# A change to a kernel

A Trainium2 kernel in raw Bass. Each change is traced through the code before it is run; then its result is given, and at the end why.

## The inputs

From the reference program:

~~~python
D_MODEL = 1024
BATCH = 1
SEQ = 2048
DEPTH = 1
ATT_HEADS = 8
ATT_KV_HEADS = 2
HEAD_DIM = 64
ATT_WIDTH = ATT_HEADS * HEAD_DIM
KV_WIDTH = ATT_KV_HEADS * HEAD_DIM
IDX_HEADS = 8
IDX_DIM = 64
TOPK_MAX = 256
Q_BLOCK = 128
ROPE_THETA = 500000.0
ROPE_FRACTION = 4
HG_HEADS = 4
HG_KDIM = 128
HG_VDIM = 128
HG_FWIDTH = HG_HEADS * HG_KDIM
HG_WIDTH = HG_HEADS * HG_VDIM
CHUNK = 64
MIX_WIDTH = ATT_WIDTH + HG_WIDTH
D_FF = ((-(-8 * D_MODEL // 3) + 255) // 256) * 256
NORM_EPS = 1e-6
IN_SPLITS = (ATT_WIDTH, KV_WIDTH, KV_WIDTH, IDX_HEADS * IDX_DIM, IDX_DIM, IDX_HEADS,
             HG_FWIDTH, HG_FWIDTH, HG_WIDTH, HG_WIDTH)
IN_WIDTH = sum(IN_SPLITS)
kernel_name = "hymba_dsa_hgrn2_sandwich_layer"
_drawn_inputs = setup_inputs
def setup_inputs(seed: int = 0) -> dict:
    key = jax.random.key(seed)
    ks = jax.random.split(key, 13)
    f32 = jnp.float32
    def w(k, shape, fan_in):
        return jax.random.normal(k, shape, f32) * (fan_in ** -0.5)
    def gain(k, shape):
        return 1.0 + 0.02 * jax.random.normal(k, shape, f32)
    return {
        "x": jax.random.normal(ks[0], (BATCH, SEQ, D_MODEL), f32),
        "norm_pre_mix": gain(ks[1], (DEPTH, D_MODEL)),
        "w_in": w(ks[2], (DEPTH, D_MODEL, IN_WIDTH), D_MODEL),
        "w_out": w(ks[3], (DEPTH, MIX_WIDTH, D_MODEL), MIX_WIDTH),
        "norm_post_mix": gain(ks[4], (DEPTH, D_MODEL)),
        "hg_lower_bound": jax.random.normal(ks[5], (DEPTH + 1, HG_FWIDTH), f32),
        "hg_out_norm": gain(ks[6], (DEPTH, HG_WIDTH)),
        "norm_pre_ffn": gain(ks[7], (DEPTH, D_MODEL)),
        "w_gate": w(ks[8], (DEPTH, D_MODEL, D_FF), D_MODEL),
        "w_up": w(ks[9], (DEPTH, D_MODEL, D_FF), D_MODEL),
        "w_down": w(ks[10], (DEPTH, D_FF, D_MODEL), D_FF),
        "norm_post_ffn": gain(ks[11], (DEPTH, D_MODEL)),
    }
def setup_inputs(seed=0):
    import zlib
    import numpy as np
    out = dict(_drawn_inputs(seed))
    spreads = {}
    factors = {'norm_post_mix': 3.496,
     'hg_out_norm': 3.459,
     'norm_pre_ffn': 3.443,
     'norm_post_ffn': 4.894}
    for name, (base, spread) in spreads.items():
        noise = np.random.default_rng([zlib.crc32(name.encode()), seed]).standard_normal(out[name].shape)
        drawn = base * np.exp(spread * noise) if base else spread * noise
        out[name] = __import__('jax').numpy.asarray(drawn.astype(out[name].dtype))
    for name, factor in factors.items():
        out[name] = (out[name] * factor).astype(out[name].dtype)
    return out
~~~

## The kernel

This version passes the check below. Parts that the changes do not touch are left out, as marked.

~~~python
from contextlib import ExitStack
import numpy as np
import concourse.bass as bass
from concourse import mybir
F32 = mybir.dt.float32
F32R = mybir.dt.float32r
BF16 = mybir.dt.bfloat16
ALU = mybir.AluOpType
ACT = mybir.ActivationFunctionType
AX_X = mybir.AxisListType.X
P = 128
T, D = 2048, 1024
NB = T // P
KD = D // P
HEADS, KV, HD = 8, 2, 64
# ... lines 16 to 18 left out
HG, HK = 4, 128
# ... lines 20 to 33 left out
LEVELS = (64, 32, 16, 8, 4, 2, 1)
NM = len(LEVELS) + 1
# ... lines 36 to 38 left out
def shape_constants():
    t = np.arange(P)
    ident = np.eye(P, dtype=np.float32)
    sums = np.zeros((P, NM + 1, P), np.float32)
    pick = np.zeros((P, NM, P), np.float32)
# ... lines 44 to 48 left out
    sums[:, NM - 1] = u <= tt
    sums[:, NM] = u > tt
    pick[:, NM - 1] = u == tt
# ... lines 52 to 58 left out
def project_phase(nc, a, proj_d):
    with ExitStack() as ctx:
        def sb(name, shape, dt=F32):
            return ctx.enter_context(nc.sbuf_tensor(name, shape, dt))
        def sem(name):
            return ctx.enter_context(nc.semaphore(name))
# ... lines 65 to 78 left out
        ps = ctx.enter_context(nc.psum_tensor("ps_proj", [P, 8, 512], F32))
# ... lines 80 to 129 left out
        def _(pool):
            nc.gpsimd.memset(mhalf[:], -0.5).then_inc(pool_step, 1)
            pool.wait_ge(pool_step, 1)
            for i in range(NB):
                s = slice(i % 2, i % 2 + 1)
                pool.wait_ge(ss_ready, i + 1)
                nc.gpsimd.tensor_scalar(var[:, s], ss[:, s], 1.0 / D, EPS, ALU.mult, ALU.add).then_inc(pool_step, 1)
# ... lines 137 to 187 left out
        def _(dve):
# ... lines 189 to 194 left out
            def split_lo(i):
                for k in range(2):
                    dve.wait_ge(h_hi_ready, 2 * i + k + 1)
                    to = slice(4 * k, 4 * k + 4), slice(i * P, (i + 1) * P)
                    nc.vector.tensor_tensor(h_lo[:, to[0], to[1]],
                                            ps[:, (2 * i + k) % 4, :].rearrange("p (k t) -> p k t", k=4),
                                            h_hi[:, to[0], to[1]].bitcast(F32),
# ... lines 202 to 217 left out
        def _(pe):
            pe.wait_ge(const_in, 32)
            def turn(i):
                pe.wait_ge(xn_ready, i + 1)
                for k in range(2):
# ... lines 223 to 225 left out
                    for q in range(4):
                        last = nc.tensor.transpose(ps[:, n % 4, q * P:(q + 1) * P],
                                                   xt[:, i % 3, (4 * k + q) * P:(4 * k + q + 1) * P], ident[:])
                    last.then_inc(xT_ready, 1)
            def product(i, u, bank):
                tok, out = slice(i * P, (i + 1) * P), ps[:, bank, 0:CW]
                for k in range(KD):
                    nc.tensor.matmul(out, h_hi[:, k, tok], w_hi[:, u, k, :], start=(k == 0), stop=False)
                    nc.tensor.matmul(out, h_hi[:, k, tok], w_lo[:, u, k, :], start=False, stop=False)
                    last = nc.tensor.matmul(out, h_lo[:, k, tok], w_hi[:, u, k, :], start=False,
                                            stop=(k == KD - 1))
                last.then_inc(tile_done, 1)
# ... lines 238 to 257 left out
def mix_phase(nc, a, proj_d, mix_d):
    NK = lambda b: (b + 1) * P
    NCH = lambda b: -(-NK(b) // 512)
    pairs_of = lambda b: -(-NK(b) // 1024)
# ... lines 262 to 264 left out
    with ExitStack() as ctx:
# ... lines 266 to 269 left out
        def sem(name):
            return ctx.enter_context(nc.semaphore("m_" + name))
        ident = sb("ident_m", [P, P])
        sums = sb("sums", [P, NM + 1, P], F32R)
        pick = sb("pick", [P, NM, P])
# ... lines 275 to 322 left out
        decay = sb("decay", [P, 2, NM, P])
        qe = sb("qe", [P, 2, NM, P])
        ke = sb("ke", [P, 2, NM - 1, P])
        am = sb("am", [P, 2, NM, P])
# ... lines 327 to 337 left out
        SC = psum("SC", [P, 512])
# ... lines 339 to 342 left out
        pool_step, dve_step, act_step = sem("pool_step"), sem("dve_step"), sem("act_step")
        bounds_step = sem("bounds_step")
        lb_ready = sem("lb_ready")
        rows_ready = sem("rows_ready")
        sb_full, sb_free = sem("sb_full"), sem("sb_free")
        hi_out = sem("hi_out")
        doubled = {"q": sem("q_doubled"), "qi": sem("qi_doubled")}
        sums_ready = sem("sums_ready")
        sa_full = sem("sa_full")
        sa_free_act, sa_free_dve = sem("sa_free_act"), sem("sa_free_dve")
        rel_read = sem("rel_read")
        bias_ready = sem("bias_ready")
        mid_ready, counted = sem("mid_ready"), sem("counted")
        left_ready, left_max = sem("left_ready"), sem("left_max")
        nmx_ready, prob_ready = sem("nmx_ready"), sem("prob_ready")
        pv_done = sem("pv_done")
        sig_ready = sem("sig_ready")
        hq_ready, hk_ready, gg_ready = sem("hq_ready"), sem("hk_ready"), sem("gg_ready")
        logf_ready = sem("logf_ready")
# ... lines 362 to 367 stand in the diff
        stored = sem("stored")
        use, reader, sb_use, pt_order, idx_order, hi_order = {}, [], {}, {}, {}, {}
        def enter(key, who):
            use[key] = len(reader)
            reader.append(who)
        def enter_split(key):
            hi_order[key] = len(hi_order)
            enter(key, "dve")
        def openings(b):
            return ([("keys", 0)] if b == 0 else []) + ([("qi", b + 1)] if 2 <= b + 1 < NB else []) + \
                [("q", b)] + ([("keys", b + 1)] if b + 1 < NB else [])
        def enter_idx(b, chunks):
            for c in chunks:
                for h in range(IH):
                    idx_order[b, c, h] = len(idx_order)
                    enter(("idx", b, c, h), "act")
        def enter_scores(b, h):
            for p in range(pairs_of(b)):
                enter(("att", b, h, p), "dve")
        for key in openings(0):
# ... lines 388 to 402 stand in the diff
                else:
                    enter(("kv", b), "dve")
                    for key in openings(b + 1) if b + 1 < NB else []:
                        enter_split(key)
            for h in range(HEADS):
                for c in range(NCH(b)):
                    sb_use["pT", b, h, c] = len(sb_use)
                    pt_order[b, h, c] = len(pt_order)
        def pair(key):
            return SA[:, use[key] % 2, :]
        def bank(key):
            return SBk[:, sb_use[key] % 2, :]
        def wait_pair_read(eng, n):
            done = reader[:n + 1].count(reader[n])
            eng.wait_ge(sa_free_act if reader[n] == "act" else sa_free_dve, done)
        def wait_pair_free(eng, key):
            if use[key] >= 2:
                wait_pair_read(eng, use[key] - 2)
        def wait_pair_full(eng, key):
            eng.wait_ge(sa_full, use[key] + 1)
# ... lines 423 to 425 left out
        def linker(eng, step):
            count = [0]
            def link(ins):
                count[0] += 1
                ins.then_inc(step, 1)
                eng.wait_ge(step, count[0])
            return link
# ... lines 433 to 436 left out
        def _(sp):
            sp.dma_start(ident[:], a["c_ident"]).then_inc(const_in, 16)
            sp.dma_start(prob[:, 0, 0:(NM + 1) * P].rearrange("p (m t) -> p m t", t=P), a["c_sums"])\
              .then_inc(const_in, 16)
            for to, name in ((pick, "c_pick"), (causal, "c_causal"), (rope, "c_rope")):
                sp.dma_start(to[:], a[name]).then_inc(const_in, 16)
# ... lines 443 to 449 left out
            def load_hgrn(b):
                if b >= 2:
                    sp.wait_ge(ho_done, HG * (b - 1))
# ... lines 453 to 471 left out
        def _(pool):
            g = nc.gpsimd
            link = linker(pool, pool_step)
            link(g.memset(mhalf[:], -0.5))
# ... lines 476 to 478 left out
            def prep(b):
                pool.wait_ge(row_in[b % 2], 16 * (b // 2 + 1))
                r = row[:, b % 2, :]
                for c0, n_heads in ((Q0, HEADS + KV), (QI0, IH + 1)):
# ... lines 483 to 486 left out
                    for n, (xx, cs) in enumerate(((x1, cos), (x2, sin), (x2, cos), (x1, sin))):
                        last = g.tensor_tensor(rt[:, n, 0:n_heads, :], xx, cs, ALU.mult)
                    link(last)
                    g.tensor_tensor(x1, rt[:, 0, 0:n_heads, :], rt[:, 1, 0:n_heads, :], ALU.subtract)
                    link(g.tensor_tensor(x2, rt[:, 2, 0:n_heads, :], rt[:, 3, 0:n_heads, :], ALU.add))
                if b >= 4:
                    pool.wait_ge(rel_read, idx_order[b - 2, pairs_of(b - 2) - 1, IH - 1] + 1)
# ... lines 494 to 496 left out
            def gates(b):
# ... lines 498 to 503 left out
                link(g.tensor_tensor(fg[:], sig[:, 1, :], lb[:, 1, :], ALU.mult))
                g.tensor_tensor(hk[:], lb[:, 1, :], fg[:], ALU.subtract)
                link(g.tensor_tensor(hq[:], r[:, HQ0:HQ0 + 512], sig[:, 0, :], ALU.mult))
                g.tensor_tensor(fg[:], lb[:, 0, :], fg[:], ALU.add).then_inc(hk_ready, 1)
                g.tensor_tensor(hq[:], r[:, HQ0:HQ0 + 512], hq[:], ALU.add).then_inc(hq_ready, 1)
            def log_low(b):
                pool.wait_ge(fg_hi_ready, b + 1)
                g.tensor_tensor(fg_lo[:], fg[:], fg_hi[:].bitcast(F32), ALU.subtract).then_inc(fg_lo_ready, 1)
            def tail_keys(b):
                wait_pair_read(pool, use["tail", b])
                g.tensor_tensor(khat[:], khat[:], hk[:], ALU.mult).then_inc(khat_ready, 1)
            def output_gate(b):
                z = row[:, b % 2, HG0:HG0 + 512]
                if b >= 1:
                    pool.wait_ge(hg_half, b)
                link(g.tensor_tensor(gg[:], z, sig[:, 2, :], ALU.mult))
                link(g.tensor_tensor(gg[:], gg[:], z, ALU.add))
                g.tensor_tensor(gg[:], gg[:], g_hg[:], ALU.mult).then_inc(gg_ready, 1)
            def level_keys(b, h):
                n = HG * b + h
                wait_pair_read(pool, use["decay", b, h])
                if n >= 2:
# ... lines 526 to 531 stand in the diff
                    pool.wait_ge(hg_half, b)
                link(g.tensor_scalar(hvar[:], hss[:], 1.0 / HK, EPS, ALU.mult, ALU.add))
                g.tensor_tensor(hrstd[:], hvar[:], mhalf[:], ALU.pow).then_inc(hrstd_ready, 1)
            prep(0)
            prep(1)
            gates(0)
            link(g.tensor_scalar(g_hg[:], g_hg[:], 0.5, None, ALU.mult))
            log_low(0)
            for b in range(NB):
                tail_keys(b)
                level_keys(b, 0)
# ... lines 543 to 553 stand in the diff
                if b + 1 < NB:
                    log_low(b + 1)
                norm(b)
        @block.scalar
        def _(act):
            s = nc.scalar
            act.wait_ge(bounds_step, 1)
            s.activation(lb[:], lb[:], ACT.Exp).then_inc(bounds_step, 1)
            act.wait_ge(const_in, 8 * 16)
            s.activation(sums[:], prob[:, 0, 0:(NM + 1) * P].rearrange("p (m t) -> p m t", t=P), ACT.Copy)\
             .then_inc(sums_ready, 1)
            def high(key):
                what, b = key
                wait_pair_full(act, key)
                if what == "keys":
                    s.activation(KT[0:HD, :, b * P:(b + 1) * P], heads(pair(key)[0:HD, 0:3 * P], 3), ACT.Copy)\
                     .then_inc(hi_out, 1)
                else:
                    to = qT if what == "q" else qiT
                    s.activation(to[HD:P, 0], heads(pair(key)[0:HD], 8), ACT.Copy)
                    s.activation(to[0:HD, 0], heads(pair(key)[0:HD], 8), ACT.Copy)\
                     .then_inc(hi_out, 1)
            def idx(b):
                for c in range(pairs_of(b)):
                    if c == 1:
                        opening(b - 1)
# ... lines 580 to 587 left out
            def double(b):
                for key in openings(b):
                    if key[0] != "keys":
                        to = qT if key[0] == "q" else qiT
                        wait_pair_read(act, use[key])
                        s.activation(to[HD:P, 1], to[0:HD, 1].bitcast(F32), ACT.Copy).then_inc(doubled[key[0]], 1)
# ... lines 594 to 610 left out
            def opening(b):
                wait_pair_full(act, ("hqk", b))
                s.activation(hqT[:], heads(pair(("hqk", b))[:, 0:512]), ACT.Copy, scale=0.5)
                s.activation(hkT[:], heads(pair(("hqk", b))[:, 512:1024]), ACT.Copy).then_inc(sa_free_act, 1)
                wait_pair_full(act, ("tail", b))
                s.activation(khat[:], pair(("tail", b))[:, 0:512], ACT.Exp).then_inc(sa_free_act, 1)
            def decays(b, h):
# ... lines 618 to 622 left out
                s.activation(decay[:, h % 2], heads(pair(("decay", b, h)), NM), ACT.Exp).then_inc(sa_free_act, 1)
            def squares(b):
                act.wait_ge(ho_done, HG * (b + 1))
# ... lines 626 to 629 left out
                for h in range(HG):
                    last = s.activation(osq[:, h, :], osb[:, h, :], ACT.Square, accum_out=hss[:, h:h + 1])
                last.then_inc(hss_ready, 1)
            def softmax(b, h):
                act.wait_ge(nmx_ready, HEADS * b + h + 1)
                pr = prob[:, h % 2, 0:NK(b)]
                s.activation(pr, pr, ACT.Exp, bias=nmx[:, h:h + 1], scale=SM_SCALE,
                             accum_out=den[:, h:h + 1]).then_inc(prob_ready, 1)
            def turned_probs(b, h):
                for c in range(NCH(b)):
                    key = ("pT", b, h, c)
                    w = min(512, NK(b) - 512 * c)
                    m = pt_order[b, h, c]
                    act.wait_ge(sb_full, sb_use[key] + 1)
                    if m >= 2:
                        act.wait_ge(pv_done, m - 1)
                    s.activation(pT[:, m % 2, 0:w], bank(key)[:, 0:w], ACT.Copy).then_inc(sb_free, 1)
            for key in openings(0):
                high(key)
            double(0)
# ... lines 650 to 659 stand in the diff
                    turned_probs(b, 2 * g)
                    softmax(b, 2 * g + 1)
                    count(b + 1, 3 * g)
                    if g + 1 < HG:
                        decays(b, g + 1)
                    if g == 2 and b + 1 < NB:
                        gates(b + 1)
                    if g == 3 and b + 1 < NB:
                        log_gates(b + 1)
                        for key in openings(b + 1):
                            high(key)
                    turned_probs(b, 2 * g + 1)
                    count(b + 1, 3 * g + 1)
                    if g + 1 < HG:
                        softmax(b, 2 * g + 2)
                    count(b + 1, 3 * g + 2)
                if b + 1 < NB:
                    double(b + 1)
                squares(b)
        @block.vector
        def _(dve):
            v = nc.vector
            link = linker(dve, dve_step)
# ... lines 683 to 688 left out
            link(v.memset(state[:], 0.0))
            dve.wait_ge(const_in, 8 * 16)
            link(v.tensor_tensor(lbw[:], lb[:, 0, :], lb[:, 1, :], ALU.max))
# ... lines 692 to 694 left out
            link(v.tensor_tensor(lbw[:], lb[:, 0, :], lb[:, 1, :], ALU.add))
            link(v.reciprocal(lbw[:], lbw[:]))
            link(v.tensor_tensor(lb[:, 0, :], lb[:, 0, :], lbw[:], ALU.mult))
            v.tensor_scalar(lb[:, 1, :], lb[:, 0, :], -0.5, 0.5, ALU.mult, ALU.add)
            v.tensor_scalar(lb[:, 0, :], lb[:, 0, :], 0.5, 0.5, ALU.mult, ALU.add).then_inc(lb_ready, 1)
            def low(key):
# ... lines 701 to 706 left out
                else:
                    to = (qT if what == "q" else qiT)[0:HD]
# ... lines 709 to 712 left out
                    v.tensor_tensor(to[:, 1], heads(pair(key)[0:HD], 8), to[:, 0].bitcast(F32),
                                    ALU.subtract).then_inc(sa_free_dve, 1)
            def accumulate(b):
                for c in range(pairs_of(b)):
                    w = min(1024, NK(b) - 1024 * c)
                    to = score[:, 1024 * c:1024 * c + w]
                    for h in range(IH):
                        n = idx_order[b, c, h]
                        wait_pair_read(dve, use["idx", b, c, h])
                        x, wi = rel[:, n % 2, 0:w], wis[:, b % 2, h:h + 1]
                        if h == 0:
                            ins = v.tensor_scalar(to, x, wi, None, ALU.mult)
                        else:
                            ins = v.scalar_tensor_tensor(to, x, wi, to, ALU.mult, ALU.add)
                        ins.then_inc(rel_read, 1)
                        dve.wait_ge(rel_read, n + 1)
            def halve(t):
                link(v.tensor_scalar(mid[:], ends[:, 0:1], ends[:, 1:2], 0.5, ALU.add, ALU.mult))
                link(v.tensor_scalar(above[:, 0:NK(t)], score[:, 0:NK(t)], mid[:, 0:1], None, ALU.is_gt, ALU.add,
                                     accum_out=cnt[:]))
                link(v.scalar_tensor_tensor(side[:], sign[:], cnt[:, 0:1], goal[:], ALU.mult, ALU.is_gt))
                link(v.copy_predicated(ends[:], side[:], mid[:].broadcast_to([P, 2])))
            def ask(t):
                v.tensor_scalar(mid[:], ends[:, 0:1], ends[:, 1:2], 0.5, ALU.add, ALU.mult).then_inc(mid_ready, 1)
            def answer(t, k):
                dve.wait_ge(counted, COUNTS * (t - 2) + k)
                link(v.scalar_tensor_tensor(side[:], act_sign[:], act_cnt[:, 0:1], act_goal[:], ALU.mult, ALU.is_gt))
                link(v.copy_predicated(ends[:], side[:], mid[:].broadcast_to([P, 2])))
# ... lines 741 to 746 left out
            def topk_part(t, part):
# ... lines 748 to 754 left out
                if part == 0:
                    v.tensor_reduce(ends[:, 0:1], score[:, 0:NK(t)], AX_X, ALU.max)
                    link(v.tensor_reduce(ends[:, 1:2], score[:, 0:NK(t)], AX_X, ALU.min))
                    link(v.tensor_tensor(score[:, own], score[:, own], causal[:], ALU.add))
# ... lines 759 to 767 left out
                elif part == 10:
# ... lines 769 to 771 left out
                    link(v.tensor_scalar(above[:, 0:NK(t)], score[:, 0:NK(t)], ends[:, 0:1], None, ALU.is_gt,
                                         ALU.add, accum_out=cnt[:]))
                    v.tensor_scalar(left[:], cnt[:], -1.0, float(TOPK), ALU.mult, ALU.add).then_inc(left_ready, 1)
                    link(v.scalar_tensor_tensor(score[:, 0:NK(t)], above[:, 0:NK(t)], TAKEN, score[:, 0:NK(t)],
                                                ALU.mult, ALU.add))
                else:
                    for ins in take8(t):
                        link(ins)
                    dve.wait_ge(left_max, t - 1)
                    link(v.tensor_copy(left_int[:], left_all[:]))
                    most = dve.value_load(left_int[0:1, 0:1], min_val=0, max_val=TOPK)
                    with dve.If(most > 8):
                        with dve.Fori(8, most, 8):
                            v.tensor_scalar(left[:], left[:], -8.0, None, ALU.add)
# ... lines 786 to 790 left out
            def level_queries(b, h):
                n = HG * b + h
                wait_pair_read(dve, use["decay", b, h])
                v.tensor_copy(elast[:, h:h + 1], decay[:, h % 2, NM - 1, P - 1:P])
                if n >= 2:
                    dve.wait_ge(ho_done, n - 1)
                v.tensor_tensor(qe[:, h % 2], decay[:, h % 2], hqT[:, h:h + 1, :].broadcast_to([P, NM, P]),
                                ALU.mult).then_inc(qe_ready, 1)
            def levels(b, h):
                n = HG * b + h
                wait_pair_full(dve, ("level", b, h))
                if n >= 2:
                    dve.wait_ge(ho_done, n - 1)
                v.tensor_tensor(am[:, h % 2], heads(pair(("level", b, h)), NM), pick[:], ALU.mult)\
                 .then_inc(sa_free_dve, 1)
            def new_state(b):
                wait_pair_full(dve, ("kv", b))
                dve.wait_ge(qe_ready, HG * (b + 1))
                if b >= 1:
                    dve.wait_ge(ho_done, HG * b)
                for h in range(HG):
                    last = v.scalar_tensor_tensor(state[:, (b + 1) % 2, h, :], state[:, b % 2, h, :], elast[:, h:h + 1],
                                                  heads(pair(("kv", b))[:, 0:512])[:, h, :], ALU.mult, ALU.add)
                last.then_inc(sa_free_dve, 1)
                wait_pair_read(dve, use["kv", b])
            def hgrn_half(b):
# ... lines 817 to 820 left out
                for h in range(HG):
                    last = v.scalar_tensor_tensor(mix[:, 512 + h * HK:512 + (h + 1) * HK], osb[:, h, :],
                                                  hrstd[:, h:h + 1], gg[:, h * HK:(h + 1) * HK], ALU.mult, ALU.mult)
                last.then_inc(hg_half, 1)
            def scores(b, h):
# ... lines 826 to 832 left out
                for p in range(pairs_of(b)):
# ... lines 834 to 837 left out
                    v.tensor_tensor_reduce(prob[:, h % 2, cols], pair(key)[:, 0:w], bias[:, b % 2, cols], 1.0,
                                           TAKEN, ALU.add, ALU.max, mxp[:, h, p:p + 1]).then_inc(sa_free_dve, 1)
                wait_pair_read(dve, use[key])
                if pairs_of(b) == 2:
                    link(v.tensor_tensor(mxp[:, h, 0:1], mxp[:, h, 0:1], mxp[:, h, 1:2], ALU.max))
                v.tensor_scalar(nmx[:, h:h + 1], mxp[:, h, 0:1], -SM_SCALE, None, ALU.mult).then_inc(nmx_ready, 1)
            def attention_half(b):
                dve.wait_ge(pv_done, pt_order[b, HEADS - 1, NCH(b) - 1] + 1)
                if b >= 1:
                    dve.wait_ge(stored, 16 * b)
                link(v.reciprocal(rden[:], den[:]))
                v.tensor_tensor(mix[:, 0:512].rearrange("p (h d) -> p h d", d=HD),
                                SC[:].rearrange("p (h d) -> p h d", d=HD),
                                rden[:].unsqueeze(2).broadcast_to([P, HEADS, HD]), ALU.mult).then_inc(att_half, 1)
            for key in openings(0):
                low(key)
            topk_part(0, 0)
            for b in range(NB):
                def part(n, t=b + 1):
                    if t < NB:
                        topk_part(t, n)
                if b >= 1:
                    attention_half(b - 1)
                if 2 <= b + 1 < NB:
                    accumulate(b + 1)
                if b >= 1:
                    hgrn_half(b - 1)
# ... lines 865 to 873 stand in the diff
                        scores(b, 2 * g + 2)
                    else:
                        new_state(b)
                        for key in openings(b + 1) if b + 1 < NB else []:
                            low(key)
                    part(3 * g + 2)
            attention_half(NB - 1)
            hgrn_half(NB - 1)
        @block.tensor
        def _(pe):
            t = nc.tensor
            pe.wait_ge(const_in, 8 * 16)
            pe.wait_ge(sums_ready, 1)
            def turn(src, to, n):
                for j in range(n):
                    last = t.transpose(to[:, j * P:(j + 1) * P], src(j), ident[:])
                return last
            def open_split(key):
                what, b = key
# ... lines 893 to 896 left out
                for h, c0 in enumerate(first):
                    last = t.transpose(pair(key)[0:HD, h * P:(h + 1) * P], row[:, b % 2, c0:c0 + HD], ident[:])
                last.then_inc(sa_full, 1)
            def opening(b):
                pe.wait_ge(hq_ready, b + 1)
                wait_pair_free(pe, ("hqk", b))
                turn(lambda j: (hq if j < HG else hk)[:, j % HG * P:(j % HG + 1) * P], pair(("hqk", b)), 2 * HG)\
                    .then_inc(sa_full, 1)
                pe.wait_ge(fg_lo_ready, b + 1)
                wait_pair_free(pe, ("tail", b))
                t.matmul(pair(("tail", b))[:, 0:512], sums[:, NM, :], fg_hi[:], start=True, stop=False)
                t.matmul(pair(("tail", b))[:, 0:512], sums[:, NM, :], fg_lo[:], start=False, stop=True)\
                 .then_inc(sa_full, 1)
            def two_passes(to, q, k):
                t.matmul(to, q[:, 0], k, start=True, stop=False)
                return t.matmul(to, q[:, 1], k, start=False, stop=True)
            def idx(b):
                wait_pair_read(pe, use["keys", b])
                pe.wait_ge(doubled["qi"], b - 1)
                for c in range(pairs_of(b)):
                    if c == 1:
                        opening(b - 1)
                    for h in range(IH):
                        key = ("idx", b, c, h)
                        wait_pair_free(pe, key)
                        for k0 in range(1024 * c, min(NK(b), 1024 * (c + 1)), 512):
                            w = min(512, NK(b) - k0)
                            last = two_passes(pair(key)[:, k0 - 1024 * c:k0 - 1024 * c + w], qiT[:, :, h, :],
                                              KT[:, KV, k0:k0 + w])
                        last.then_inc(sa_full, 1)
            def decays(b, h):
                key = ("decay", b, h)
                wait_pair_free(pe, key)
                for m in range(2):
                    for fg_part, start in ((fg_hi, True), (fg_lo, False)):
                        last = t.matmul(pair(key)[:, 512 * m:512 * (m + 1)], fg_part[:, h * HK:(h + 1) * HK],
                                        sums[:, 4 * m:4 * m + 4, :], start=start, stop=not start)
                last.then_inc(sa_full, 1)
            def levels(b, h):
                pe.wait_ge(qe_ready, HG * b + h + 1)
                pe.wait_ge(ke_ready, HG * b + h + 1)
                wait_pair_free(pe, ("level", b, h))
                out = heads(pair(("level", b, h)), NM)
                for m in range(NM - 1):
                    t.matmul(out[:, m, :], ke[:, h % 2, m, :], qe[:, h % 2, m, :], start=True, stop=True)
                t.matmul(out[:, NM - 1, :], hkT[:, h, :], hqT[:, h, :], start=True, stop=True).then_inc(sa_full, 1)
            def output(b, h):
                if h == 0 and b >= 1:
                    pe.wait_ge(ho_out, b)
# ... lines 946 to 956 stand in the diff
                wait_pair_free(pe, key)
                for h in range(HG):
                    last = t.matmul(pair(key)[:, h * HK:(h + 1) * HK], khat[:, h * HK:(h + 1) * HK], v[:, h, :],
                                    start=True, stop=True)
                last.then_inc(sa_full, 1)
            def scores(b, h):
                for p in range(pairs_of(b)):
                    key = ("att", b, h, p)
                    wait_pair_free(pe, key)
                    for k0 in range(1024 * p, min(NK(b), 1024 * (p + 1)), 512):
                        w = min(512, NK(b) - k0)
                        last = two_passes(pair(key)[:, k0 - 1024 * p:k0 - 1024 * p + w], qT[:, :, h, :],
                                          KT[:, h // GROUP, k0:k0 + w])
                    last.then_inc(sa_full, 1)
            def values(b, h):
                def blocks(c):
                    return range(4 * c, min(4 * c + 4, b + 1))
                def turn_probs(c):
                    wait_bank_free(pe, ("pT", b, h, c))
                    turn(lambda j: prob[:, h % 2, (4 * c + j) * P:(4 * c + j + 1) * P], bank(("pT", b, h, c)),
                         len(blocks(c))).then_inc(sb_full, 1)
                def product(c):
                    g = h // GROUP
                    pe.wait_ge(sb_free, sb_use["pT", b, h, c] + 1)
                    if b >= 1 and h == 0 and c == 0:
                        pe.wait_ge(att_half, b)
                    for kb in blocks(c):
                        last = t.matmul(SC[:, h * HD:(h + 1) * HD], pT[:, pt_order[b, h, c] % 2, (kb % 4) * P:(kb % 4 + 1) * P],
                                        V[:, kb, g * HD:(g + 1) * HD], start=(kb == 0), stop=(kb == b))
                    last.then_inc(pv_done, 1)
                pe.wait_ge(prob_ready, HEADS * b + h + 1)
                for c in range(NCH(b)):
                    turn_probs(c)
                    if c:
                        product(c - 1)
                product(NCH(b) - 1)
# ... lines 993 to 1010 stand in the diff
                        key_values(b)
                    if g >= 1:
                        output(b, g - 1)
                    if g + 1 < HG:
                        scores(b, 2 * g + 2)
                    elif b + 1 < NB:
                        for key in openings(b + 1):
                            open_split(key)
                    values(b, 2 * g + 1)
                output(b, HG - 1)
def out_phase(nc, a, mix_d, x1_d, h2_d):
    with ExitStack() as ctx:
        def sb(name, shape, dt=F32):
            return ctx.enter_context(nc.sbuf_tensor(name, shape, dt))
        def sem(name):
            return ctx.enter_context(nc.semaphore("o_" + name))
        w_raw = sb("wo_raw", [P, KD, D])
        w_hi = sb("wo_hi", [P, KD, D], F32R)
        w_lo = sb("wo_lo", [P, KD, D], F32R)
# ... lines 1030 to 1046 left out
        pm = ctx.enter_context(nc.psum_tensor("pm", [P, KD, P], F32))
        ph = ctx.enter_context(nc.psum_tensor("ph", [P, KD, P], F32))
# ... lines 1049 to 1104 left out
        def _(pool):
# ... lines 1106 to 1108 left out
            def root(c, ready, n, done, step):
                c = slice(c, c + 1)
                wait(pool, ready, n)
                nc.gpsimd.tensor_tensor(var[:, c], ss[:, c], eps[:], ALU.add).then_inc(pool_step, 1)
# ... lines 1113 to 1161 left out
        def _(dve):
# ... lines 1163 to 1177 left out
            def step(i, half, u):
# ... lines 1179 to 1187 left out
                v.tensor_tensor(xt[:, u, :], xt[:, u, :], normed[:], ALU.add).then_inc(added, 1)
# ... lines 1189 to 1191 left out
        def _(pe):
            def turn_mix(i, u, half):
                wait(pe, mix_in[u], 16 * (half + 1))
                wait(pe, m_lo_ready, i)
                for k in range(KD):
                    last = nc.tensor.transpose(pm[:, k, :], mt[:, u, k * P:(k + 1) * P], ident[:])
                last.then_inc(m_turned, 1)
            def turn_x1(i, u):
                wait(pe, xn_ready, i + 1)
                wait(pe, hT_ready, i)
                for k in range(KD):
                    last = nc.tensor.transpose(ph[:, k, :], xn[:, u, k * P:(k + 1) * P], ident[:])
                last.then_inc(h_turned, 1)
            def step(i, half, u):
# ... lines 1206 to 1209 left out
                for k in range(KD):
                    if known(i, 0):
                        wait(pe, w_lo_ready, k + 1)
                    for n in range(2):
# ... lines 1214 to 1216 left out
                        last = nc.tensor.matmul(o, m_lo[:, u, k, :], w_hi[:, k, c], start=False, stop=(k == KD - 1))
                last.then_inc(rows_done, 1)
# ... lines 1219 to 1224 left out
def ffn_phase(nc, a, x1_d, h2_d, out):
    with ExitStack() as ctx:
        def sb(name, shape, dt=F32):
            return ctx.enter_context(nc.sbuf_tensor(name, shape, dt))
        def sem(name):
            return ctx.enter_context(nc.semaphore("f_" + name))
# ... lines 1231 to 1247 left out
        ps = ctx.enter_context(nc.psum_tensor("ps_dense", [P, 8, 512], F32))
# ... lines 1249 to 1298 left out
        def _(sp):
            def load_unit(s, k):
                wait(sp, w_lo_ready, NU * s + k)
                kind, what = units[k]
                if kind == "up":
                    src, to = a["w_gu"][what], w_raw[:]
                else:
                    src = a["w_down"][what[0] * P:(what[-1] + 1) * P, :].rearrange("(j p) n -> p j n", p=P)
                    to = w_raw[:, 0:width(k)].rearrange("p (j n) -> p j n", n=D)
                sp.dma_start(to, src).then_inc(w_in, 16)
# ... lines 1309 to 1317 left out
            def superblock(s, more):
                for k in range(2, NU):
# ... lines 1320 to 1324 left out
                    if more and k in H_UNITS:
                        load_h(s + 1, H_UNITS.index(k))
                if more:
# ... lines 1328 to 1335 left out
        def _(pool):
# ... lines 1337 to 1339 left out
            def superblock(s, more):
                for i in range(TS):
                    c = slice(i, i + 1)
                    wait(pool, ss_rows, TS * s + i + 1)
                    nc.gpsimd.tensor_tensor(var[:, c], ss[:, c], eps[:], ALU.add).then_inc(pool_step, 1)
# ... lines 1345 to 1348 left out
        def _(act):
            def split_w(s, k):
                wait(act, w_in, 16 * (NU * s + k + 1))
                if k >= 2:
                    wait_unit(act, s, k - 2)
                elif not isinstance(s, int) or s > 0:
                    wait_unit(act, s - 1, NU + k - 2)
                nc.scalar.activation(w_hi[:, k % 2, 0:width(k)], w_raw[:, 0:width(k)], ACT.Copy)\
                  .then_inc(w_hi_ready, 1)
# ... lines 1358 to 1364 left out
            split_w(0, 0)
            for i in range(TS):
                split_h(0, i)
            split_w(0, 1)
            def superblock(s, more):
                for f in range(NF):
                    wait(act, up_done, NF * s + f + 1)
                    wait(act, hid_lo_ready, NF * s + max(f - 1, 0))
                    nc.scalar.activation(act_up[:, f % 2, :], ps[:, 2 * (f % 4), :], ACT.Silu)\
                      .then_inc(silu_ready, 1)
                    wait(act, hidden, NF * s + f + 1)
                    nc.scalar.activation(hid_hi[:, f, :], act_up[:, f % 2, :], ACT.Copy).then_inc(hid_hi_ready, 1)
                    split_w(s, f + 2)
                for k in range(NF + 2, NU):
                    split_w(s, k)
                    if more and k - 2 in H_UNITS:
                        split_h(s + 1, H_UNITS.index(k - 2))
                if more:
                    split_w(s + 1, 0)
                for i in range(TS):
                    wait(act, rows_done, TS * s + i + 1)
# ... lines 1386 to 1393 stand in the diff
            def split_w(s, k):
                wait(dve, w_hi_ready, NU * s + k + 1)
                w = slice(0, width(k))
                nc.vector.tensor_tensor(w_lo[:, k % 2, w], w_raw[:, w], w_hi[:, k % 2, w].bitcast(F32),
                                        ALU.subtract).then_inc(w_lo_ready, 1)
            def split_h(s, i):
                wait(dve, h_hi_ready, TS * s + i + 1)
                tok = slice(i * P, (i + 1) * P)
                nc.vector.tensor_tensor(h_lo[:, :, tok], h_source(s, i), h_hi[:, :, tok].bitcast(F32),
                                        ALU.subtract).then_inc(h_lo_ready, 1)
            split_w(0, 0)
            for i in range(TS):
                split_h(0, i)
            split_w(0, 1)
            wait(dve, const_in, 16)
            def superblock(s, more):
                for f in range(NF):
                    wait(dve, silu_ready, NF * s + f + 1)
                    au = act_up[:, f % 2, :]
                    nc.vector.tensor_tensor(au, au, ps[:, 2 * (f % 4) + 1, :], ALU.mult).then_inc(hidden, 1)
                    wait(dve, hid_hi_ready, NF * s + f + 1)
                    nc.vector.tensor_tensor(hid_lo[:, f, :], au, hid_hi[:, f, :].bitcast(F32),
                                            ALU.subtract).then_inc(hid_lo_ready, 1)
                    split_w(s, f + 2)
                for k in range(NF + 2, NU):
                    split_w(s, k)
                    if more and k - 2 in H_UNITS:
                        split_h(s + 1, H_UNITS.index(k - 2))
                if more:
                    split_w(s + 1, 0)
                wait(dve, x_in, 16 * (s + 1))
                for i in range(TS):
                    wait(dve, rstd_rows, TS * s + i + 1)
                    nc.vector.scalar_tensor_tensor(tb[:, i % 2, :], ps[:, 2 * i:2 * i + 2, :].rearrange("p a b -> p (a b)"),
# ... lines 1428 to 1434 stand in the diff
        def _(pe):
            def superblock(s, more):
                wait(pe, h_lo_ready, TS * (s + 1))
                for f in range(NF):
                    wait(pe, w_lo_ready, NU * s + f + 1)
                    if f >= 4:
                        wait(pe, hidden, NF * s + f - 3)
                    else:
                        wait(pe, scaled, TS * (s - 1) + f + 1)
                    for m in range(2):
                        for c in range(KD):
                            w = slice((m * KD + c) * P, (m * KD + c + 1) * P)
                            o = ps[:, 2 * (f % 4) + m, :]
                            nc.tensor.matmul(o, w_hi[:, f % 2, w], h_hi[:, c, :], start=(c == 0), stop=False)
                            nc.tensor.matmul(o, w_hi[:, f % 2, w], h_lo[:, c, :], start=False, stop=False)
                            last = nc.tensor.matmul(o, w_lo[:, f % 2, w], h_hi[:, c, :], start=False,
                                                    stop=(c == KD - 1))
                    last.then_inc(up_done, 1)
                for k in range(NF, NU):
                    wait(pe, w_lo_ready, NU * s + k + 1)
                    for j, c in enumerate(units[k][1]):
# ... lines 1456 to 1458 left out
                        for i in ((2, 3, 0, 1) if first else range(TS)):
# ... lines 1460 to 1465 left out
                            for lhs, w, start, stop in ((hid_hi, w_hi, True, False), (hid_hi, w_lo, False, False),
                                                        (hid_lo, w_hi, False, True)):
                                for n in range(2):
                                    last = nc.tensor.matmul(ps[:, 2 * i + n, :], lhs[:, c, tok],
                                                            w[:, k % 2, j * D + n * 512:j * D + n * 512 + 512],
                                                            start=start and first, stop=stop and final)
                            if final:
                                last.then_inc(rows_done, 1)
                    if k < NU - 1:
                        last.then_inc(down_unit, 1)
# ... lines 1476 to 1508 left out
~~~

## The check

Each version is built for the chip and then run in the instruction-level simulator with its race detector on. The run must end, and the outputs must be finite and agree with the reference within bounds. A version can fail by a data race, a semaphore race, a deadlock, NaN or inf, wrong values, a read of memory that it has not written, or a refusal by the build. The simulator fills memory that was never written with NaN and refuses most reads of bytes that still belong to an earlier tile. The race detector takes semaphore waits and drains, with what follows from them, as order. Queue order serves between TensorE's matmuls and transposes, except in the row-tile case below; on another engine it does not order a compute instruction's write after an earlier compute instruction's read, whatever the distance. It also counts as data races, when nothing orders them, two engines on one PSUM bank and 32-partition quadrant, reads included; two matmuls from different row tiles of one tiling mode into one bank and quadrant; and two Pool instructions in which different Q7 cores both read or both write the same 16 partitions, the cores being counted from each operand's start partition. A wait on an engine's compute instruction covers its earlier compute instructions. Most reads of SBUF or PSUM bytes last written under another tensor's name are refused, padding included.

## Change 1, to the kernel above

~~~diff
--- before.py
+++ after.py
@@ -362,6 +362,7 @@
         fg_hi_ready, fg_lo_ready = sem("fg_hi_ready"), sem("fg_lo_ready")
         khat_ready = sem("khat_ready")
         qe_ready, ke_ready = sem("qe_ready"), sem("ke_ready")
+        am_ready = sem("am_ready")
         ho_done, ho_out = sem("ho_done"), sem("ho_out")
         hss_ready, hrstd_ready = sem("hss_ready"), sem("hrstd_ready")
         hg_half, att_half = sem("hg_half"), sem("att_half")
@@ -388,15 +389,19 @@
             enter_split(key)
         for b in range(NB):
             chunks = pairs_of(b + 1) if 2 <= b + 1 < NB else 0
-            enter_idx(b + 1, range(min(1, chunks)))
+            before = 1 if chunks > 1 else 0
+            enter_idx(b + 1, range(before))
             enter(("hqk", b), "act")
             enter(("tail", b), "act")
-            enter_idx(b + 1, range(1, chunks))
+            enter_idx(b + 1, range(before, chunks))
             enter(("decay", b, 0), "act")
             enter_scores(b, 0)
             for g in range(HG):
+                if g == 0:
+                    enter(("level", b, g), "dve")
                 enter_scores(b, 2 * g + 1)
-                enter(("level", b, g), "dve")
+                if g:
+                    enter(("level", b, g), "dve")
                 if g + 1 < HG:
                     enter(("decay", b, g + 1), "act")
                     enter_scores(b, 2 * g + 2)
@@ -526,6 +531,12 @@
                     wait_pair_full(pool, ("level", (n - 2) // HG, (n - 2) % HG))
                 g.tensor_tensor(ke[:, h % 2], decay[:, h % 2, 0:NM - 1, :],
                                 hkT[:, h:h + 1, :].broadcast_to([P, NM - 1, P]), ALU.mult).then_inc(ke_ready, 1)
+            def level_sum(b, h):
+                wait_pair_read(pool, use["level", b, h])
+                x = am[:, h % 2]
+                link(g.tensor_tensor(x[:, 0:4, :], x[:, 0:4, :], x[:, 4:8, :], ALU.add))
+                link(g.tensor_tensor(x[:, 0:2, :], x[:, 0:2, :], x[:, 2:4, :], ALU.add))
+                g.tensor_tensor(x[:, 0:1, :], x[:, 0:1, :], x[:, 1:2, :], ALU.add).then_inc(am_ready, 1)
             def norm(b):
                 pool.wait_ge(hss_ready, b + 1)
                 if b >= 1:
@@ -543,11 +554,15 @@
                 if b + 2 < NB:
                     prep(b + 2)
                 level_keys(b, 1)
+                level_sum(b, 0)
                 output_gate(b)
                 level_keys(b, 2)
+                level_sum(b, 1)
                 level_keys(b, 3)
+                level_sum(b, 2)
                 if b + 1 < NB:
                     gates(b + 1)
+                level_sum(b, 3)
                 if 2 <= b + 1 < NB:
                     pool.wait_ge(left_ready, b)
                     g.partition_all_reduce(left_all[:], left[:], P, bass.bass_isa.ReduceOp.max).then_inc(left_max, 1)
@@ -650,10 +665,10 @@
             gates(0)
             log_gates(0)
             for b in range(NB):
+                if not (2 <= b + 1 < NB and pairs_of(b + 1) > 1):
+                    opening(b)
                 if 2 <= b + 1 < NB:
                     idx(b + 1)
-                if not (2 <= b + 1 < NB and pairs_of(b + 1) > 1):
-                    opening(b)
                 decays(b, 0)
                 softmax(b, 0)
                 for g in range(HG):
@@ -865,9 +880,12 @@
                 level_queries(b, 0)
                 scores(b, 0)
                 for g in range(HG):
+                    if g == 0:
+                        levels(b, g)
                     scores(b, 2 * g + 1)
                     part(3 * g)
-                    levels(b, g)
+                    if g:
+                        levels(b, g)
                     part(3 * g + 1)
                     if g + 1 < HG:
                         level_queries(b, g + 1)
@@ -946,11 +964,9 @@
                     wait_pair_read(pe, use["kv", b - 1])
                 to = heads(SD[:])[:, h, :]
                 t.matmul(to, qe[:, h % 2, NM - 1, :], state[:, b % 2, h, :], start=True, stop=False)
-                wait_pair_read(pe, use["level", b, h])
+                pe.wait_ge(am_ready, HG * b + h + 1)
                 v = heads(row[:, b % 2, HI0:HI0 + 512])
-                for m in range(NM):
-                    last = t.matmul(to, am[:, h % 2, m, :], v[:, h, :], start=False, stop=(m == NM - 1))
-                last.then_inc(ho_done, 1)
+                t.matmul(to, am[:, h % 2, 0, :], v[:, h, :], start=False, stop=True).then_inc(ho_done, 1)
             def key_values(b):
                 key, v = ("kv", b), heads(row[:, b % 2, HI0:HI0 + 512])
                 pe.wait_ge(khat_ready, b + 1)
@@ -993,18 +1009,21 @@
             for key in openings(0):
                 open_split(key)
             for b in range(NB):
+                if not (2 <= b + 1 < NB and pairs_of(b + 1) > 1):
+                    opening(b)
                 if 2 <= b + 1 < NB:
                     idx(b + 1)
-                if not (2 <= b + 1 < NB and pairs_of(b + 1) > 1):
-                    opening(b)
                 decays(b, 0)
                 wait_pair_read(pe, use["keys", b])
                 pe.wait_ge(doubled["q"], b + 1)
                 scores(b, 0)
                 for g in range(HG):
+                    if g == 0:
+                        levels(b, g)
                     scores(b, 2 * g + 1)
                     values(b, 2 * g)
-                    levels(b, g)
+                    if g:
+                        levels(b, g)
                     if g + 1 < HG:
                         decays(b, g + 1)
                     else:
@@ -1386,8 +1405,8 @@
                     wait(act, added, TS * s + max(i - 1, 0))
                     nc.scalar.activation(tb[:, i % 2, :], ps[:, 2 * i:2 * i + 2, :].rearrange("p a b -> p (a b)"),
                                          ACT.Square, scale=D ** -0.5, accum_out=ss[:, i:i + 1]).then_inc(ss_rows, 1)
-                if more:
-                    split_w(s + 1, 1)
+                    if more and i == 2:
+                        split_w(s + 1, 1)
             superblocks(act, superblock)
         @block.vector
         def _(dve):
@@ -1428,7 +1447,7 @@
                                                    rstd[:, i:i + 1], g_out[:], ALU.mult, ALU.mult).then_inc(scaled, 1)
                     wait(dve, scaled, TS * s + i + 1)
                     nc.vector.tensor_tensor(xs[:, i, :], xs[:, i, :], tb[:, i % 2, :], ALU.add).then_inc(added, 1)
-                    if more and i == 1:
+                    if more and i == 0:
                         split_w(s + 1, 1)
             superblocks(dve, superblock)
         @block.tensor
~~~

### Trace

**Step 1. The diff, hunk by hunk.**
- Adds semaphore `am_ready`.
- Changes the `SA` order list: with at most one idx chunk, `hqk` and `tail` come before idx; with two they stay between the chunks. `level(b,0)` goes before `scores(b,1)`.
- Adds Pool `level_sum(b, h)`: in-place tree sum of `am[:, h%2]` from 8 planes to 1.
- Places `level_sum` 0 to 3 in the Pool loop.
- ACT: `opening(b)` before `idx(b+1)` in the one-chunk case.
- DVE: `levels(b,0)` before `scores(b,1)`.
- PE `output`: one matmul on plane 0 after `am_ready`, instead of NM matmuls after the level pair's read.
- PE: the same moves of `opening` and `levels`.
- FFN ACT: `split_w(s+1,1)` moves from after the row loop to after row 2. FFN DVE: it moves from row 1 to row 0.

**Step 2. Does the list match every queue?**
- `pairs_of(b+1)` is 1 for b+1 = 2..7 and 2 for 8..15. At b=0, chunks=0: list hqk, tail, decay; PE `opening(0)`, `decays(0,0)`.
- At b=3, chunks=1, before=0: hqk, tail, idx c0; PE and ACT run `opening(3)` then `idx(4)`.
- At b=9, before=1: idx c0, hqk, tail, idx c1; both `idx` bodies call `opening(b-1)` at c==1.
- At b=15: chunks=0, `opening(15)` first.
- Within a block the list gives decay0, att0, level0, att1, decay1, att2, att3, level1. PE issues the same, and DVE reads att0, level0, att1, matching the `sa_free_dve` counts. The relative idx order is unchanged, so `rel_read` numbers hold.

**Step 3. ACT `opening(b)` earlier: are `hqT`, `hkT` and `khat` free?** Their readers are PE `levels(b-1,3)`, DVE `level_queries(b-1,3)`, Pool `level_keys(b-1,3)` and PE `key_values(b-1)`. ACT ends block b-1 with `squares(b-1)`, whose `act.wait_ge(ho_done, HG * (b + 1))` becomes 4b. PE `output(b-1,3)` follows `levels(b-1,3)`, which waited on `qe_ready` and `ke_ready`. That wait orders all four readers, without the idx work.

**Step 4. PE `opening(b)` earlier: can its producers be stuck behind idx?** It needs `hq_ready` and `fg_lo_ready` at b+1. Pool supplies both in iteration b-1; `log_low(b)` follows the all-reduce, which needs `left_ready` from DVE part 10 of block b-1. None of these needs `idx(b+1)` or the accumulation of b+1. `hk` is covered too, since `hq_ready` sits on a later Pool instruction. The next idx pair waits for the hqk pair's read, and ACT does that read first as well.

**Step 5. `level_sum` data.** `am` is F32 `[P, 2, 8, P]`, in SBUF. The adds cover planes 0:4 with 4:8, 0:2 with 2:4, and 0 with 1. All operands have the same partitions, so each Q7 core stays on its own 16, and `link` waits between dependent adds. The first read follows `wait_pair_read(pool, use["level", b, h])`, a wait on the increment carried by DVE's `am` write. Pool adds in SBUF are legal. The eight products share `v[:, h, :]`, so summing left operands first gives the same result up to rounding.

**Step 6. Reuse of `am[h%2]`.** DVE `levels` n waits `ho_done` n-1, so output n-2 is complete. That output waited `am_ready` n-1, so Pool's three adds are complete too. For n=2: `ho_done` 1, `am_ready` 1. For n=63: 62 and 62. PE's replaced wait loses nothing: `am_ready` follows the DVE read of the level pair. The `kv` wait for `state` remains. `SD` still gets start=True, then an accumulating matmul with stop=True, and `ho_done` still rises once per head.

**Step 7. Deadlock in the first group?** PE `levels(b,0)` now precedes `scores(b,1)` and needs `ke_ready` 4b+1. Pool `level_keys(b,0)` needs ACT's tail and decay(b,0) reads, both before `softmax(b,0)`, and level n-2 full, from block b-1. Pool arrives after `norm(b-1)`, which needs `squares(b-1)` and an older `hg_half`. `qe_ready` comes from `level_queries(b,0)`, ahead of `scores(b,0)`; `hgrn_half(b-1)` before it needs `output_gate(b-1)` and `norm(b-1)` among Pool's new neighbours. No cycle.

**Step 8. Deadlock in later groups?**
- `output(b,0)` is in PE g=1, after `levels(b,1)`, which already required `level_keys(b,1)`. Pool then needs only DVE `levels(b,0)`, done earlier.
- `level_sum(b,1)` follows `level_keys(b,2)`, already required by PE `levels(b,2)`; `output(b,1)` comes after it. `output_gate(b)` waits `hg_half` b, signalled at DVE's block start.
- `level_sum(b,2)` precedes `gates(b+1)`. ACT's `log_gates(b+1)` at g=3 then depends on DVE `levels(b,2)`, at g=2 after part 6. Its counts belong to ACT calls before g=3.
- Does `level_sum(b,3)` after `gates(b+1)` let `output(b,3)` wait on itself through a row load? ACT issues `log_gates(b+1)` before `turned_probs(b,7)`, so those gates must already precede `values(b,7)` and hence `output(b,3)`. Of `ho_done`, `load_hgrn(b+1)` needs 4b only. The sum needs DVE `levels(b,3)`, which precedes part 10, and part 11 alone needs `left_max`. No cycle.

**Step 9. FFN splits.** DVE row 0 raises `added` to 4s+1, then waits for ACT's split. ACT row 2 needs `added` 4s+1, so it runs and then splits. ACT row 3 needs 4s+2, reached after DVE resumes. Row 1 of ACT needs only 4s. The load of unit 1 waits for `w_lo_ready` of unit 0, split before both row loops.

Can ACT overwrite `w_hi[:, 1]` while PE computes row 3 from it? At i=2 the loop has only waited `rows_done` 4s+3. The split itself calls `wait_unit(act, s, NU - 1)`; its body is left out. `down_unit` is raised only for k < NU-1, so the call has to cover the last unit another way, `rows_done` being the printed signal. SP's tail for `more` is also left out; a wait there for row 1 before loading unit 1 would hang, but no printed line shows one.

**Step 10. Weighing.** The riskiest new access is Pool's in-place sum in `am`, closed by the level pair wait before it and `am_ready` plus `ho_done` after it. The remaining risk is in unprinted `wait_unit` and SP lines. No printed line produces a fault, so the forecast is that the version passes.

Verdict before the run: it passes the check (chance of passing: 83 in 100).

### Result

The version passed the check.

## Why change 1 passed

A near version deadlocked:

~~~text
DeadlockException: Deadlock detected!
simulate(): machine quiescent with 16 timeline(s) still parked — deadlock:
  core 0 I-18731: parked on SemWait { wait: SyncWait { sync_type: semaphore, id: 212, ant_name: Some("f_added"), wait_mode: sem_ge_imm, wait_value: Some(2), wait_reg: None }, receive_overhead_ns: 0 }
  core 0 I-19054: parked on SemWait { wait: SyncWait { sync_type: semaphore, id: 209, ant_name: Some("f_ss_rows"), wait_mode: sem_ge_imm, wait_value: Some(4), wait_reg: None }, receive_overhead_ns: 35 }
[cut]
~~~

From that version to this one:

~~~diff
--- before.py
+++ after.py
@@ -1406,6 +1406,6 @@
                     nc.scalar.activation(tb[:, i % 2, :], ps[:, 2 * i:2 * i + 2, :].rearrange("p a b -> p (a b)"),
                                          ACT.Square, scale=D ** -0.5, accum_out=ss[:, i:i + 1]).then_inc(ss_rows, 1)
-                if more:
-                    split_w(s + 1, 1)
+                    if more and i == 2:
+                        split_w(s + 1, 1)
             superblocks(act, superblock)
         @block.vector
~~~

The tightest place is the FFN row loop. DVE now runs `split_w(s + 1, 1)` after row 0, and its first line waits for `w_hi_ready`, which ACT's split of the same unit raises. Before ACT computes row i it waits `added` to `TS * s + max(i - 1, 0)`: at s=0 that is 0, 0, 1, 2 for rows 0 to 3. DVE raises `added` to 1 in row 0 and to 2 only in row 1, after its split.

In the near version ACT split only after the whole loop. ACT row 3 needed `added` 2, DVE needed ACT's split before it could reach row 1, and neither could go on. The message fits: one instruction is parked on `f_added` at 2, the value that ACT's row 3 waits for. Another is parked on `f_ss_rows` at 4, likely Pool waiting for the increment that row 3 would give.

The line `if more and i == 2:` puts ACT's split before that wait. Row 2 needs only `added` 1, so ACT reaches the split, DVE resumes, and row 1 supplies the 2. The rule comes from the code: the two engines' queues must not wait on each other in a cycle. The kernel before the change had DVE split after row 1, when `added` already stood at 2, so ACT's later split was reachable. The Trainium skill's page "Debugging Trainium Hangs" lists unsatisfiable semaphore waits as a usual cause of a hang.

On a chip. No chip run of this version is shown, and a pass in the simulator leaves that open.

The trace in hindsight. The forecast was right. Step 9 decided it: ACT's row 2 needs `added` 4s+1, its split follows, and row 3's 4s+2 comes after DVE resumes. These are the values in which the near version locked, at s=0 with 2. Step 9 rested on left-out lines for `wait_unit` and for SP's loads under `more`. The pass settles, for the simulator, its doubts that ACT could overwrite `w_hi[:, 1]` too early or that SP could hang. It also agrees with steps 7 and 8, which found no cycle through `level_sum`, and with steps 5 and 6 on the reuse of `am`.

To carry over. When a step that waits on another engine's result moves earlier in a loop, check that the producer reaches its matching step before any wait that only the consumer's later iterations can satisfy, using the actual semaphore values per row.
